# A change to a kernel

A Trainium2 kernel in Tile. Each change is traced through the code before it is run; then its result is given, and at the end why.

## The inputs

From the reference program:

~~~python
D_MODEL = 1024
BATCH = 1
SEQ = 4096
DEPTH = 2
N_HEADS = 16
N_KV_HEADS = 4
HEAD_DIM = 64
GROUP = N_HEADS // N_KV_HEADS
ATTN_WIDTH = N_HEADS * HEAD_DIM
KV_WIDTH = N_KV_HEADS * HEAD_DIM
WINDOW = 128
BLOCK = 128
ATTN_IN = 2 * ATTN_WIDTH + 2 * KV_WIDTH
POOL_WIDTH = D_MODEL
POOL_WINDOWS = (2, 4, 8, 16)
N_POOL_GROUPS = len(POOL_WINDOWS)
POOL_GC = POOL_WIDTH // N_POOL_GROUPS
POOL_IN = 2 * POOL_WIDTH
N_MIXERS = 2
N_A = (DEPTH + 1) // 2
N_B = DEPTH // 2
EPS = 1e-6
kernel_name = "hybrid_swa_sink_multiscale_pool"
_drawn_inputs = setup_inputs
def setup_inputs(seed: int = 0) -> dict:
    key = jax.random.key(seed)
    ks = jax.random.split(key, 12)
    out_scale = 1.0 / math.sqrt(2.0 * DEPTH)
    x = jax.random.normal(ks[0], (BATCH, SEQ, D_MODEL), jnp.float32)
    norm_g = 1.0 + 0.05 * jax.random.normal(ks[1], (DEPTH, D_MODEL), jnp.float32)
    attn_w_in = jax.random.normal(ks[2], (N_A, D_MODEL, ATTN_IN), jnp.float32) * D_MODEL ** -0.5
    attn_sinks = 0.5 * jax.random.normal(ks[3], (N_A, N_HEADS), jnp.float32)
    attn_w_out = jax.random.normal(ks[4], (N_A, ATTN_WIDTH, D_MODEL), jnp.float32) * ATTN_WIDTH ** -0.5 * out_scale
    pool_w_in = jax.random.normal(ks[5], (N_B, D_MODEL, POOL_IN), jnp.float32) * D_MODEL ** -0.5
    pool_w_mix = jax.random.normal(ks[6], (N_B, N_POOL_GROUPS, POOL_GC, POOL_GC), jnp.float32) * POOL_GC ** -0.5
    pool_scale = 1.0 + 0.1 * jax.random.normal(ks[7], (N_B, POOL_WIDTH), jnp.float32)
    pool_w_out = jax.random.normal(ks[8], (N_B, POOL_WIDTH, D_MODEL), jnp.float32) * POOL_WIDTH ** -0.5 * out_scale
    final_g = 1.0 + 0.05 * jax.random.normal(ks[9], (D_MODEL,), jnp.float32)
    return {"x": x, "norm_g": norm_g, "attn_w_in": attn_w_in, "attn_sinks": attn_sinks,
            "attn_w_out": attn_w_out, "pool_w_in": pool_w_in, "pool_w_mix": pool_w_mix,
            "pool_scale": pool_scale, "pool_w_out": pool_w_out, "final_g": final_g}
def setup_inputs(seed=0):
    import zlib
    import numpy as np
    out = dict(_drawn_inputs(seed))
    spreads = {}
    factors = {'norm_g': 2.839, 'attn_sinks': 31.392}
    for name, (base, spread) in spreads.items():
        noise = np.random.default_rng([zlib.crc32(name.encode()), seed]).standard_normal(out[name].shape)
        drawn = base * np.exp(spread * noise) if base else spread * noise
        out[name] = __import__('jax').numpy.asarray(drawn.astype(out[name].dtype))
    for name, factor in factors.items():
        out[name] = (out[name] * factor).astype(out[name].dtype)
    return out
~~~

## The kernel

This version passes the check below.

~~~python
from contextlib import ExitStack
import concourse.bass as bass
import concourse.tile as tile
from concourse import mybir
from concourse._compat import with_exitstack
from concourse.masks import make_identity
F32 = mybir.dt.float32
F32R = mybir.dt.float32r
I8 = mybir.dt.int8
AF = mybir.ActivationFunctionType
ALU = mybir.AluOpType
AX = mybir.AxisListType
PSUM = bass.MemoryType.PSUM
DRAM = bass.MemoryType.DRAM
S = 4096
D = 1024
NH = 16
G = 512
NG = S // G
NB = G // 128
NK = D // 128
UC = 256
NKV = 4
WINDOWS = (2, 4, 8, 16)
EPS = 1e-6
SCALE = 0.125
HUGE = -1.0e38
def f32(ap):
    return ap.bitcast(F32)
@with_exitstack
def trunk_kernel(ctx, tc, x_rows, x_q, ng, w_a_in, sinks, w_a_out, wu_t, wmix, pscale, w_b_z, w_b_out, fing, out):
    nc = tc.nc
    E = ctx.enter_context
    const = E(tc.tile_pool(name="const", bufs=1))
    dram = E(tc.tile_pool(name="dram", bufs=1, space=DRAM))
    hp = E(tc.tile_pool(name="hp", bufs=1))
    wp = E(tc.tile_pool(name="wp", bufs=1))
    sp = E(tc.tile_pool(name="sp", bufs=1))
    psum = E(tc.tile_pool(name="psum", bufs=1, space=PSUM))
    x1 = [dram.tile([4, 128, NB, UC], F32, name=f"x1_{g}") for g in range(NG)]
    wum = [dram.tile([128, NK, UC], F32, name=f"wum_{j}") for j in range(4)]
    ident = const.tile([128, 128], F32, name="ident")
    make_identity(nc, ident)
    ng_sb = const.tile([128, 2, NK], F32, name="ng_sb")
    nc.sync.dma_start(ng_sb, ng)
    nsink = const.tile([128, NH], F32, name="nsink")
    nc.sync.dma_start(nsink, sinks.partition_broadcast(128))
    sink = const.tile([128, NH], F32, name="sink")
    nc.vector.tensor_copy(sink, nsink)
    nc.vector.tensor_scalar(nsink, sink, -1.0, None, op0=ALU.mult)
    mhalf = const.tile([128, NB], F32, name="mhalf")
    nc.vector.memset(mhalf, -0.5)
    neg = const.tile([128, 1], F32, name="neg")
    nc.vector.memset(neg, HUGE)
    one8 = const.tile([128, 4, 128], I8, name="one8")
    nc.gpsimd.memset(one8, 1)
    mask = const.tile([128, 4, 128], I8, name="mask")
    nc.gpsimd.affine_select(out=mask, in_=one8, pattern=[[0, 4], [1, 128]], compare_op=ALU.is_ge,
                            fill=0.0, base=-1, channel_multiplier=-1)
    ucar = const.tile([128, 4, 2, 16], F32, name="ucar")
    nc.vector.memset(ucar, 0.0)
    cfix = const.tile([128, 4, 16], F32, name="cfix")
    nc.vector.memset(cfix, 1.0)
    for j, w in enumerate(WINDOWS):
        for t in range(w - 1):
            nc.gpsimd.memset(cfix[:, j, t:t + 1], float(w) / (t + 1))
    kt = sp.tile([128, NKV, 2, 128 + G], F32R, tag="kt", name="kt")
    vt = sp.tile([128, NB + 1, NKV, 128], F32R, tag="vt", name="vt")
    pool_tiles = {}
    nc.vector.memset(kt[:, :, :, 0:128].bitcast(F32), 0.0)
    nc.vector.memset(vt[:, 0].bitcast(F32), 0.0)
    def mm_tile(name):
        return psum.tile([128, 2, 512], F32, tag="mm", bufs=2, name=name)
    def pt_tile(name):
        return psum.tile([128, 512], F32, tag="pt", bufs=2, name=name)
    a_t = {}
    def a_tile(j, s):
        a_t[j] = sp.tile([128, 2, 2 * G], F32R, tag=f"a{j}", name=f"a{j}_{s}")
        return a_t[j]
    def split_sb(dst_hi, dst_lo, src, lo_engine=None):
        nc.scalar.copy(dst_hi, src)
        (lo_engine or nc.vector).tensor_sub(dst_lo, src, f32(dst_hi))
    events = []
    def at(t, fn, *args):
        events.append((t, len(events), fn, args))
    wtiles = {}
    wraws = {}
    def w_load(U, src, hf):
        t = wp.tile([128, 4, UC], F32, tag="wraw", bufs=3, name=f"wraw{U}_{hf}")
        nc.sync.dma_start(t, src[:, 4 * hf:4 * hf + 4, :])
        wraws[U, hf] = t
    def w_split(U, hf):
        raw = wraws.pop((U, hf))
        t = wp.tile([128, 2, 4, UC], F32R, tag="w", bufs=4, name=f"w{U}_{hf}")
        split_sb(t[:, 0], t[:, 1], raw)
        wtiles[U, hf] = t
    xns = {}
    hts = {}
    def xn_load(s):
        for b in range(NB):
            t = sp.tile([128, D], F32, tag="xn", bufs=NB, name=f"xn{s}_{b}")
            if s < NG:
                r = s * G + b * 128
                nc.sync.dma_start(t, x_rows[r:r + 128, :])
            else:
                nc.sync.dma_start(t.rearrange("p (n c) -> p n c", n=4), x1[s - NG].rearrange("n p b c -> b p n c")[b])
            xns[s, b] = t
    def rstd_of(mv, name):
        ms = const.tile([128, NB], F32, tag="ms", bufs=2, name=f"ms_{name}")
        rs = const.tile([128, NB], F32, tag="rs", bufs=2, name=f"rs_{name}")
        nc.vector.tensor_mul(ms, mv[:, :, 0], mv[:, :, 0])
        nc.vector.scalar_tensor_tensor(ms, ms, EPS, mv[:, :, 1], op0=ALU.add, op1=ALU.add)
        nc.gpsimd.tensor_tensor(rs, ms, mhalf, op=ALU.pow)
        return rs
    mvs = {}
    def xn_stats(s, b):
        if b == 0:
            mvs[s] = const.tile([128, NB, 2], F32, tag="mv", bufs=2, name=f"mv{s}")
        st = const.tile([128, 2, 6], F32, tag="st", bufs=2, name=f"st{s}_{b}")
        for i in range(2):
            nc.vector.bn_stats(st[:, i], xns[s, b][:, 512 * i:512 * i + 512])
        nc.vector.bn_aggr(mvs[s][:, b], st)
        if b == NB - 1:
            rs = rstd_of(mvs.pop(s), f"n{s}")
            for c in range(NB):
                nc.vector.tensor_scalar(xns[s, c], xns[s, c], rs[:, c:c + 1], None, op0=ALU.mult)
    def h_chunk(s, k):
        p = pt_tile(f"xT{s}_{k}")
        for b in range(NB):
            nc.tensor.transpose(p[:, 128 * b:128 * b + 128], xns[s, b][:, 128 * k:128 * k + 128], ident)
        h = hp.tile([128, 2, G], F32R, tag="h", bufs=NK, name=f"h{s}_{k}")
        g = ng_sb[:, s // NG, k:k + 1]
        nc.scalar.activation(h[:, 0], p, AF.Copy, scale=g)
        nc.vector.scalar_tensor_tensor(h[:, 1], p, g, f32(h[:, 0]), op0=ALU.mult, op1=ALU.subtract)
        hts[s, k] = h
    PASSES = ((0, 0), (0, 1), (1, 0))
    acc = {}
    def in_piece(U, s, k):
        if k == 0:
            acc[U] = mm_tile(f"mm{U}")
        ps, w, h = acc[U], wtiles[U, k // 4], hts[s, k]
        for c in range(2):
            for i, (wl, hl) in enumerate(PASSES):
                nc.tensor.matmul(ps[:, c], w[:, wl, k % 4, 128 * c:128 * c + 128], h[:, hl],
                                 start=(k == 0 and i == 0), stop=(k == NK - 1 and i == 2))
    def tok_piece(U, s, lhs, i8):
        if i8 == 0:
            acc[U] = mm_tile(f"mm{U}")
        ps = acc[U].rearrange("p a (b c) -> p (a b) c", b=2)
        b = i8 // 2
        for k in range(4 * (i8 % 2), 4 * (i8 % 2) + 4):
            for i, (wl, hl) in enumerate(PASSES):
                nc.tensor.matmul(ps[:, b], lhs(k, hl, b), wtiles[U, k // 4][:, wl, k % 4],
                                 start=(k == 0 and i == 0), stop=(k == NK - 1 and i == 2))
    def h_lhs(s):
        return lambda k, hl, b: hts[s, k][:, hl, 128 * b:128 * b + 128]
    def a_lhs(k, hl, b):
        o = (k % 2) * G + 128 * b
        return a_t[k // 2][:, hl, o:o + 128]
    qs = {}
    def ev_k(U, s):
        ps = acc.pop(U)
        if s > 0:
            for hl in range(2):
                nc.gpsimd.tensor_scalar(kt[:, :, hl, 0:128], f32(kt[:, :, hl, G:G + 128]), 1.0, 1.0, op0=ALU.mult, op1=ALU.mult)
        for j in range(NKV):
            r = 64 * (j % 2)
            src = ps[r:r + 64, j // 2]
            for d in (r, 64 - r):
                nc.scalar.copy(kt[d:d + 64, j, 0, 128:], src)
            for d in (r, 64 - r):
                nc.vector.tensor_sub(kt[d:d + 64, j, 1, 128:], src, f32(kt[r:r + 64, j, 0, 128:]))
    def ev_q(U, s, j):
        ps = acc.pop(U)
        q = sp.tile([128, 4, G], F32R, tag="q", bufs=2, name=f"q{s}_{j}")
        for h in range(4):
            r = 64 * (h % 2)
            src = ps[r:r + 64, h // 2]
            nc.scalar.copy(q[r:r + 64, h], src)
            nc.vector.tensor_sub(q[64 - r:128 - r, h], src, f32(q[r:r + 64, h]))
        qs[s, j] = q
    def ev_v(U, s):
        ps = acc.pop(U)
        if s > 0:
            nc.gpsimd.tensor_scalar(vt[:, 0], f32(vt[:, NB]), 1.0, 1.0, op0=ALU.mult, op1=ALU.mult)
        for c in range(NB):
            src = ps.rearrange("p a (b j d) -> p (a b) j d", b=2, j=NKV)[:, c]
            nc.scalar.copy(vt[:, 1 + c, :, 0:64], src)
            nc.vector.tensor_sub(vt[:, 1 + c, :, 64:128], src, f32(vt[:, 1 + c, :, 0:64]))
    szs = {}
    def ev_z(U, s, j):
        ps = acc.pop(U)
        sz = sp.tile([128, 2, G], F32, tag="sz", bufs=1, name=f"sz{s}_{j}")
        for c in range(2):
            th = sp.tile([128, G], F32, tag="th", bufs=2, name=f"th{s}_{j}_{c}")
            nc.scalar.activation(th, ps[:, c], AF.Tanh, scale=0.5)
            nc.vector.scalar_tensor_tensor(sz[:, c], th, 1.0, ps[:, c], op0=ALU.add, op1=ALU.mult)
        szs[s, j] = sz
    def gate(s, j, o):
        sz = szs.pop((s, j)).rearrange("p c t -> p (c t)")
        nc.vector.scalar_tensor_tensor(sz, o.rearrange("p c t -> p (c t)"), 0.5, sz, op0=ALU.mult, op1=ALU.mult)
        a = a_tile(j, s)
        split_sb(a[:, 0], a[:, 1], sz)
    its = {}
    obufs = {}
    def it_scores(s, j, b):
        ps = psum.tile([128, 4, 256], F32, tag="s", bufs=1, name=f"s{s}_{j}_{b}")
        for h in range(4):
            for hl in range(2):
                nc.tensor.matmul(ps[:, h], qs[s, j][:, h, 128 * b:128 * b + 128], kt[:, j, hl, 128 * b:128 * b + 256],
                                 start=(hl == 0), stop=(hl == 1))
        sc = ps[:, :, 128:256]
        if s == 0 and b == 0:
            nc.vector.copy_predicated(sc, mask, neg.unsqueeze(2).to_broadcast([128, 4, 128]))
        else:
            nc.vector.copy_predicated(sc, mask, ps[:, :, 0:128])
        mx = const.tile([128, 4], F32, tag="mx", bufs=2, name=f"mx{s}_{j}_{b}")
        nm = const.tile([128, 4], F32, tag="nm", bufs=2, name=f"nm{s}_{j}_{b}")
        es = const.tile([128, 4], F32, tag="es", bufs=2, name=f"es{s}_{j}_{b}")
        sm = const.tile([128, 4], F32, tag="sm", bufs=2, name=f"sm{s}_{j}_{b}")
        nc.vector.tensor_reduce(mx, sc, axis=AX.X, op=ALU.max)
        nc.vector.scalar_tensor_tensor(nm, mx, -SCALE, nsink[:, 4 * j:4 * j + 4], op0=ALU.mult, op1=ALU.min)
        P = sp.tile([128, 4, 128], F32, tag="P", bufs=2, name=f"P{s}_{j}_{b}")
        for h in range(4):
            nc.scalar.activation(P[:, h], sc[:, h], AF.Exp, bias=nm[:, h:h + 1], scale=SCALE, accum_out=sm[:, h:h + 1])
        nc.vector.tensor_add(es, nm, sink[:, 4 * j:4 * j + 4])
        nc.scalar.activation(es, es, AF.Exp)
        nc.vector.tensor_add(sm, sm, es)
        nc.vector.reciprocal(sm, sm)
        nc.gpsimd.tensor_mul(P, P, sm.unsqueeze(2).to_broadcast([128, 4, 128]))
        its[s, j, b] = P
    def it_turn(s, j, b):
        P = its.pop((s, j, b))
        p = pt_tile(f"pT{s}_{j}_{b}")
        for h in range(4):
            nc.tensor.transpose(p[:, 128 * h:128 * h + 128], P[:, h], ident)
        tp = sp.tile([128, 2, 4, 128], F32R, tag="tp", bufs=1, name=f"tp{s}_{j}_{b}")
        tq = sp.tile([128, 2, 4, 128], F32R, tag="tq", bufs=1, name=f"tq{s}_{j}_{b}")
        pv = p.rearrange("p (h q) -> p h q", h=4)
        nc.scalar.copy(tp[:, 0], pv)
        nc.vector.tensor_sub(tp[:, 1], pv, f32(tp[:, 0]))
        tpf, tqf = (t.rearrange("p l h q -> p (l h) q") for t in (tp, tq))
        nc.gpsimd.affine_select(out=tqf, in_=f32(tpf), pattern=[[0, 8], [1, 128]], compare_op=ALU.is_ge,
                                fill=0.0, base=0, channel_multiplier=-1)
        if not (s == 0 and b == 0):
            nc.gpsimd.affine_select(out=tpf, in_=f32(tpf), pattern=[[0, 8], [-1, 128]], compare_op=ALU.is_ge,
                                    fill=0.0, base=-1, channel_multiplier=1)
        its[s, j, b] = (tp, tq)
    def it_pv(s, j, b):
        tp, tq = its.pop((s, j, b))
        if b == 0:
            obufs[s, j] = sp.tile([128, 2, G], F32, tag="o", bufs=3, name=f"o{s}_{j}")
        o = obufs[s, j]
        po = pt_tile(f"po{s}_{j}_{b}")
        parts = [(tq, b + 1)] if s == 0 and b == 0 else [(tp, b), (tq, b + 1)]
        n = 2 * len(parts)
        i = 0
        for t, slot in parts:
            for hl in range(2):
                nc.tensor.matmul(po, vt[:, slot, j], t[:, hl].rearrange("p h q -> p (h q)"), start=(i == 0), stop=(i == n - 1))
                i += 1
        pv = po.rearrange("p (c r q) -> p c r q", c=2, r=2)
        tmp = sp.tile([128, 2, 128], F32, tag="tmp", bufs=2, name=f"tmp{s}_{j}_{b}")
        for r in range(2):
            d, e = 64 * r, 64 - 64 * r
            nc.scalar.copy(tmp[d:d + 64], pv[e:e + 64, :, r])
            nc.vector.tensor_add(o[d:d + 64, :, 128 * b:128 * b + 128], pv[d:d + 64, :, r], tmp[d:d + 64])
    def gate_a(s, j):
        gate(s, j, obufs.pop((s, j)))
    us = {}
    def ev_u(U, s, j):
        ps = acc.pop(U)
        first = s == NG
        u = sp.tile([128, 2, G + 16], F32, tag="q", bufs=2, name=f"u{s}_{j}")
        nc.scalar.copy(u[:, :, 0:16], ucar[:, j])
        nc.scalar.copy(u[:, :, 16:], ps)
        nc.scalar.copy(ucar[:, j], u[:, :, G:G + 16])
        if "sums" not in pool_tiles:
            pool_tiles["sums"] = sp.tile([128, 2, 2, G + 16], F32, tag="vt", name="sums")
        tmps = [pool_tiles["sums"][:, i] for i in range(2)]
        w = WINDOWS[j]
        src, step, lo, i = u, 1, 0, 0
        while step < w:
            dst = tmps[i]
            lo += step
            nc.vector.tensor_add(dst[:, :, lo:], src[:, :, lo:], src[:, :, lo - step:G + 16 - step])
            src, step, i = dst, 2 * step, 1 - i
        if first:
            nc.vector.tensor_mul(src[:, :, 16:32], src[:, :, 16:32], cfix[:, j].unsqueeze(1).to_broadcast([128, 2, 16]))
        p = sp.tile([128, 2, G], F32, tag="o", bufs=3, name=f"p{s}_{j}")
        nc.vector.scalar_tensor_tensor(p, src[:, :, 16:], 1.0 / w, u[:, :, 16:], op0=ALU.mult, op1=ALU.subtract)
        us[s, j] = p
    def gate_b(s, j):
        gate(s, j, us.pop((s, j)))
    ress = {}
    rslot = [0]
    def res_load(s, n):
        if s < NG:
            t = sp.tile([128, NB, UC], F32, tag="res", bufs=2, name=f"res{s}_{n}")
            nc.sync.dma_start(t, x_q[s, n])
        else:
            i = rslot[0] % 5
            rslot[0] += 1
            if "res" not in pool_tiles:
                pool_tiles["res"] = sp.tile([128, 5, NB, UC], F32, tag="kt", name="resb")
            t = pool_tiles["res"][:, i]
            nc.sync.dma_start(t, x1[s - NG][n])
        ress[s, n] = t
    fst = {}
    def ev_o(U, s, n):
        ps = acc.pop(U).rearrange("p a (b c) -> p (a b) c", b=2)
        t = ress[s, n]
        nc.vector.tensor_add(t, t, ps)
        if s < NG:
            nc.sync.dma_start(x1[s][n], t)
            del ress[s, n]
            return
        if n == 0:
            fst[s] = const.tile([128, NB, 4, 6], F32, tag="fst", bufs=2, name=f"fst{s}")
        for b in range(NB):
            nc.vector.bn_stats(fst[s][:, b, n], t[:, b])
        if n < 3:
            return
        mv = const.tile([128, NB, 2], F32, tag="mv", bufs=2, name=f"fmv{s}")
        for b in range(NB):
            nc.vector.bn_aggr(mv[:, b], fst[s][:, b])
        rs = rstd_of(mv, f"f{s}")
        for m in range(4):
            t = ress.pop((s, m))
            for b in range(NB):
                nc.vector.scalar_tensor_tensor(t[:, b], t[:, b], rs[:, b:b + 1], fgb[:, UC * m:UC * m + UC], op0=ALU.mult, op1=ALU.mult)
            nc.sync.dma_start(out[s - NG, m], t)
    fgb = const.tile([128, D], F32, name="fgb")
    def prep():
        nc.sync.dma_start(fgb, pscale.partition_broadcast(128))
        for g2 in range(2):
            raw = wp.tile([128, 4, UC], F32, tag="wraw", bufs=3, name=f"mixraw{g2}")
            nc.sync.dma_start(raw, wmix[:, 4 * g2:4 * g2 + 4])
            wm = wp.tile([128, 2, 4, UC], F32R, tag="w", bufs=4, name=f"mix{g2}")
            split_sb(wm[:, 0], wm[:, 1], raw)
            for gg in range(2):
                g = 2 * g2 + gg
                ut = []
                for c in range(2):
                    raw = wp.tile([128, 4, UC], F32, tag="wraw", bufs=3, name=f"uraw{g}_{c}")
                    raw = raw.rearrange("p a b -> p (a b)")
                    nc.sync.dma_start(raw, wu_t[g, c])
                    t = a_tile(2 * gg + c, f"prep{g}")
                    split_sb(t[:, 0], t[:, 1], raw)
                    ut.append(t)
                for hf in range(2):
                    ps = mm_tile(f"prep{g}_{hf}").rearrange("p a (b c) -> p (a b) c", b=2)
                    for kk in range(4):
                        k = 4 * hf + kk
                        i = 0
                        for c in range(2):
                            for ul, ml in PASSES:
                                nc.tensor.matmul(ps[:, kk], ut[c][:, ul, 128 * k:128 * k + 128], wm[:, ml, 2 * gg + c],
                                                 start=(i == 0), stop=(i == 5))
                                i += 1
                    st = sp.tile([128, NB, UC], F32, tag="res", bufs=2, name=f"wst{g}_{hf}")
                    nc.vector.tensor_mul(st, ps, fgb[:, UC * g:UC * g + UC].unsqueeze(1).to_broadcast([128, 4, UC]))
                    nc.sync.dma_start(wum[g][:, 4 * hf:4 * hf + 4, :], st)
    U = 0
    def unit(kind, s, j, t):
        nonlocal U
        u = U
        U += 1
        if kind == "out":
            src = (w_a_out if s < NG else w_b_out)[j]
        elif s < NG:
            src = w_a_in[{"q": j, "k": 4, "v": 5, "z": 6 + j}[kind]]
        else:
            src = wum[j] if kind == "u" else w_b_z[j]
        at(t - 2.0, w_load, u, src, 0)
        at(t - 1.5, w_load, u, src, 1)
        at(t - 0.9, w_split, u, 0)
        at(t - 0.4, w_split, u, 1)
        if kind == "out":
            at(t - 1.6, res_load, s, j)
        for i in range(8):
            if kind == "out":
                at(t + i / 8, tok_piece, u, s, a_lhs, i)
            elif kind == "v":
                at(t + i / 8, tok_piece, u, s, h_lhs(s), i)
            else:
                at(t + i / 8, in_piece, u, s, i)
        end = t + 0.999
        if kind == "k":
            at(end, ev_k, u, s)
        elif kind == "v":
            at(end, ev_v, u, s)
        elif kind == "out":
            at(end, ev_o, u, s, j)
        else:
            at(end, {"q": ev_q, "z": ev_z, "u": ev_u}[kind], u, s, j)
    base = 0.0
    at(-9, xn_load, 0)
    for b in range(NB):
        at(-8, xn_stats, 0, b)
    for k in range(NK):
        at(-7, h_chunk, 0, k)
    at(-6, prep)
    for s in range(2 * NG + 1):
        outs = [("out", n) for n in range(4)] if s > 0 else [None] * 4
        if s < NG:
            order = [("k", 0), ("q", 0), ("v", 0), outs[0], ("q", 1), outs[1], outs[2], ("q", 2), outs[3],
                     ("z", 0), ("q", 3), ("z", 1), ("z", 2), ("z", 3)]
        elif s < 2 * NG:
            order = [("u", 0)] + outs + [("z", 0), ("u", 1), ("z", 1), ("u", 2), ("z", 2), ("u", 3), ("z", 3)]
        else:
            order = outs
        order = [o for o in order if o]
        for i, (kind, j) in enumerate(order):
            unit(kind, s - 1 if kind == "out" else s, j, base + i)
        L = len(order)
        if s < NG:
            sc = ([2.2, 2.9, 3.6, 4.3, 5.2, 5.9, 6.6, 7.3, 8.2, 8.9, 9.6, 10.3, 11.2, 11.9, 12.6, 13.3] if s else
                  [2.2, 2.8, 3.4, 4.0, 4.6, 5.1, 5.7, 6.2, 6.8, 7.3, 7.9, 8.4, 8.9, 9.4, 9.9, 10.4])
            for i in range(16):
                j, b, t = i // 4, i % 4, base + sc[i]
                at(t, it_scores, s, j, b)
                at(t + 0.75, it_turn, s, j, b)
                at(t + 1.5, it_pv, s, j, b)
            for j in range(4):
                t = max(base + order.index(("z", j)) + 1.0, base + sc[4 * j + 3] + 1.5)
                at(t, gate_a, s, j)
        elif s < 2 * NG:
            for j in range(4):
                at(base + order.index(("z", j)) + 1.0, gate_b, s, j)
        if s + 1 < 2 * NG:
            at(base + 1.5, xn_load, s + 1)
            for b in range(NB):
                at(base + 3.0 + b, xn_stats, s + 1, b)
            for k in range(NK):
                at(base + L - 1 + (k + 1) / 8 + 0.01, h_chunk, s + 1, k)
        if s == 1:
            at(base, lambda: nc.sync.dma_start(fgb, fing.partition_broadcast(128)))
        base += L
    for t, _, fn, args in sorted(events, key=lambda e: e[:2]):
        fn(*args)
_INS = ["x_rows", "x_q", "ng", "w_a_in", "sinks", "w_a_out", "wu_t", "wmix", "pscale", "w_b_z", "w_b_out", "fing"]
def _layout(np, i):
    def units(w):
        return w.reshape(NK, 128, -1, UC).transpose(2, 1, 0, 3)
    x = i["x"][0]
    w_b = i["pool_w_in"][0]
    return {
        "x_rows": x,
        "x_q": x.reshape(NG, NB, 128, 4, UC).transpose(0, 3, 2, 1, 4),
        "ng": i["norm_g"].reshape(2, NK, 128).transpose(2, 0, 1),
        "w_a_in": units(i["attn_w_in"][0]),
        "sinks": i["attn_sinks"][0],
        "w_a_out": units(i["attn_w_out"][0]),
        "wu_t": w_b[:, :D].T.reshape(4, 2, 128, D),
        "wmix": i["pool_w_mix"][0].reshape(8, 128, UC).transpose(1, 0, 2),
        "pscale": i["pool_scale"][0],
        "w_b_z": units(w_b[:, D:]),
        "w_b_out": units(i["pool_w_out"][0]),
        "fing": i["final_g"],
    }
def kernel(**inputs):
    import numpy as np
    import concourse.bacc as bacc
    from concourse.bass_utils import run_bass_kernel_spmd
    laid = _layout(np, {k: np.asarray(v) for k, v in inputs.items()})
    nc = bacc.Bacc("TRN2", target_bir_lowering=False, num_devices=1, dynamic_dma_scratch_size=1024)
    arrays, args = {}, []
    for name in _INS:
        a = np.ascontiguousarray(laid[name])
        arrays[f"in_{name}"] = a
        args.append(nc.dram_tensor(f"in_{name}", a.shape, mybir.dt.from_np(a.dtype), kind="ExternalInput").ap())
    shape = (NG, 4, 128, NB, UC)
    args.append(nc.dram_tensor("out_0", shape, F32, kind="ExternalOutput").ap())
    with tile.TileContext(nc) as tc:
        trunk_kernel(tc, *args)
    r = run_bass_kernel_spmd(nc, [arrays], core_ids=[0])
    y = r.results[0]["out_0"].reshape(shape)
    return np.ascontiguousarray(y.transpose(0, 3, 2, 1, 4).reshape(1, S, D))
~~~

## The check

Each version is built for the chip and then run in the instruction-level simulator with its race detector on. The run must end, and the outputs must be finite and agree with the reference within bounds. A version can fail by a data race, a semaphore race, a deadlock, NaN or inf, wrong values, a read of memory that it has not written, or a refusal by the build. The simulator fills memory that was never written with NaN and refuses most reads of bytes that still belong to an earlier tile. Tile gives a tile its slot at its first write; tiles of one tag take their slots in the order in which the code first writes them, while other ready work may be reordered; a deadlock over slots is found when the kernel is built.

## Change 1, to the kernel above

~~~diff
--- before.py
+++ after.py
@@ -28,7 +28,7 @@
 def f32(ap):
     return ap.bitcast(F32)
 @with_exitstack
-def trunk_kernel(ctx, tc, x_rows, x_q, ng, w_a_in, sinks, w_a_out, wu_t, wmix, pscale, w_b_z, w_b_out, fing, out):
+def trunk_kernel(ctx, tc, xt, ng, w_a_in, sinks, w_a_out, wu_t, wmix, pscale, w_b_z, w_b_out, fg, out):
     nc = tc.nc
     E = ctx.enter_context
     const = E(tc.tile_pool(name="const", bufs=1))
@@ -37,7 +37,8 @@
     wp = E(tc.tile_pool(name="wp", bufs=1))
     sp = E(tc.tile_pool(name="sp", bufs=1))
     psum = E(tc.tile_pool(name="psum", bufs=1, space=PSUM))
-    x1 = [dram.tile([4, 128, NB, UC], F32, name=f"x1_{g}") for g in range(NG)]
+    x1 = [dram.tile([4, 128, 2, G], F32, name=f"x1_{g}") for g in range(NG)]
+    rsd = [dram.tile([NB, 128], F32, name=f"rsd_{g}") for g in range(3 * NG)]
     wum = [dram.tile([128, NK, UC], F32, name=f"wum_{j}") for j in range(4)]
     ident = const.tile([128, 128], F32, name="ident")
     make_identity(nc, ident)
@@ -50,6 +51,10 @@
     nc.vector.tensor_scalar(nsink, sink, -1.0, None, op0=ALU.mult)
     mhalf = const.tile([128, NB], F32, name="mhalf")
     nc.vector.memset(mhalf, -0.5)
+    ones = const.tile([128, 1], F32, name="ones")
+    nc.vector.memset(ones, 1.0)
+    fg_sb = const.tile([128, NK], F32, name="fg_sb")
+    nc.sync.dma_start(fg_sb, fg)
     neg = const.tile([128, 1], F32, name="neg")
     nc.vector.memset(neg, HUGE)
     one8 = const.tile([128, 4, 128], I8, name="one8")
@@ -91,72 +96,83 @@
         wraws[U, hf] = t
     def w_split(U, hf):
         raw = wraws.pop((U, hf))
-        t = wp.tile([128, 2, 4, UC], F32R, tag="w", bufs=4, name=f"w{U}_{hf}")
+        t = wp.tile([128, 2, 4, UC], F32R, tag="w", bufs=3, name=f"w{U}_{hf}")
         split_sb(t[:, 0], t[:, 1], raw)
         wtiles[U, hf] = t
-    xns = {}
+    xts = {}
+    bcs = {}
+    sums = {}
     hts = {}
-    def xn_load(s):
+    def xt_load(s):
+        for n in range(4):
+            t = sp.tile([128, 2, G], F32, tag="xt", bufs=4, name=f"xt{s}_{n}")
+            nc.sync.dma_start(t, xt[s, n] if s < NG else x1[s - NG][n])
+            xts[s, n] = t
+    def square(key, n, t, engine):
+        if n == 0:
+            sums[key] = sp.tile([128, 2, G], F32, tag="sq", bufs=1, name=f"sq{key}")
+            nc.scalar.activation(sums[key], t, AF.Square)
+            return
+        q = sp.tile([128, 2, G], F32, tag="sr", bufs=1, name=f"sr{key}_{n}")
+        nc.scalar.activation(q, t, AF.Square)
+        engine.tensor_add(sums[key], sums[key], q)
+        if n == 3:
+            engine.tensor_add(sums[key][:, 0], sums[key][:, 0], sums[key][:, 1])
+    def rstd(key, near=False):
+        sq = sums.pop(key)
+        p = pt_tile(f"ms{key}")
         for b in range(NB):
-            t = sp.tile([128, D], F32, tag="xn", bufs=NB, name=f"xn{s}_{b}")
-            if s < NG:
-                r = s * G + b * 128
-                nc.sync.dma_start(t, x_rows[r:r + 128, :])
-            else:
-                nc.sync.dma_start(t.rearrange("p (n c) -> p n c", n=4), x1[s - NG].rearrange("n p b c -> b p n c")[b])
-            xns[s, b] = t
-    def rstd_of(mv, name):
-        ms = const.tile([128, NB], F32, tag="ms", bufs=2, name=f"ms_{name}")
-        rs = const.tile([128, NB], F32, tag="rs", bufs=2, name=f"rs_{name}")
-        nc.vector.tensor_mul(ms, mv[:, :, 0], mv[:, :, 0])
-        nc.vector.scalar_tensor_tensor(ms, ms, EPS, mv[:, :, 1], op0=ALU.add, op1=ALU.add)
+            nc.tensor.matmul(p[:, b:b + 1], sq[:, 0, 128 * b:128 * b + 128], ones, start=True, stop=True)
+        ms = const.tile([128, NB], F32, tag="ms", bufs=2, name=f"ms_{key}")
+        rs = const.tile([128, NB], F32, tag="rs", bufs=2, name=f"rs_{key}")
+        nc.vector.tensor_scalar(ms, p[:, 0:NB], 1.0 / D, EPS, op0=ALU.mult, op1=ALU.add)
         nc.gpsimd.tensor_tensor(rs, ms, mhalf, op=ALU.pow)
-        return rs
-    mvs = {}
-    def xn_stats(s, b):
-        if b == 0:
-            mvs[s] = const.tile([128, NB, 2], F32, tag="mv", bufs=2, name=f"mv{s}")
-        st = const.tile([128, 2, 6], F32, tag="st", bufs=2, name=f"st{s}_{b}")
-        for i in range(2):
-            nc.vector.bn_stats(st[:, i], xns[s, b][:, 512 * i:512 * i + 512])
-        nc.vector.bn_aggr(mvs[s][:, b], st)
-        if b == NB - 1:
-            rs = rstd_of(mvs.pop(s), f"n{s}")
-            for c in range(NB):
-                nc.vector.tensor_scalar(xns[s, c], xns[s, c], rs[:, c:c + 1], None, op0=ALU.mult)
+        if near:
+            p = pt_tile(f"bc{key}")
+            for b in range(NB):
+                nc.tensor.matmul(p[:, 128 * b:128 * b + 128], rs[:, b:b + 1].to_broadcast([128, 128]), ident, start=True, stop=True)
+            bcs[key] = p
+            return
+        p = pt_tile(f"rT{key}")
+        nc.tensor.transpose(p[0:NB, 0:128], rs, ident)
+        rt = const.tile([NB, 128], F32, tag="rt", bufs=2, name=f"rt_{key}")
+        nc.vector.tensor_copy(rt, p[0:NB, 0:128])
+        nc.sync.dma_start(rsd[key], rt)
+        bc = sp.tile([128, G], F32, tag="bc", bufs=1, name=f"bc{key}")
+        nc.sync.dma_start(bc, rsd[key].rearrange("b p -> (b p)").partition_broadcast(128))
+        bcs[key] = bc
+    def x_square(s, n):
+        square(s, n, xts[s, n], nc.vector if s == 0 else nc.gpsimd)
+    def x_scale(s, k):
+        t = xts[s, k // 2][:, k % 2]
+        nc.vector.scalar_tensor_tensor(t, t, ng_sb[:, s // NG, k:k + 1], bcs[s], op0=ALU.mult, op1=ALU.mult)
     def h_chunk(s, k):
-        p = pt_tile(f"xT{s}_{k}")
-        for b in range(NB):
-            nc.tensor.transpose(p[:, 128 * b:128 * b + 128], xns[s, b][:, 128 * k:128 * k + 128], ident)
         h = hp.tile([128, 2, G], F32R, tag="h", bufs=NK, name=f"h{s}_{k}")
-        g = ng_sb[:, s // NG, k:k + 1]
-        nc.scalar.activation(h[:, 0], p, AF.Copy, scale=g)
-        nc.vector.scalar_tensor_tensor(h[:, 1], p, g, f32(h[:, 0]), op0=ALU.mult, op1=ALU.subtract)
+        split_sb(h[:, 0], h[:, 1], xts[s, k // 2][:, k % 2])
         hts[s, k] = h
     PASSES = ((0, 0), (0, 1), (1, 0))
     acc = {}
-    def in_piece(U, s, k):
+    def in_piece(U, k, rhs):
         if k == 0:
             acc[U] = mm_tile(f"mm{U}")
-        ps, w, h = acc[U], wtiles[U, k // 4], hts[s, k]
+        ps, w = acc[U], wtiles[U, k // 4]
         for c in range(2):
             for i, (wl, hl) in enumerate(PASSES):
-                nc.tensor.matmul(ps[:, c], w[:, wl, k % 4, 128 * c:128 * c + 128], h[:, hl],
+                nc.tensor.matmul(ps[:, c], w[:, wl, k % 4, 128 * c:128 * c + 128], rhs(k, hl),
                                  start=(k == 0 and i == 0), stop=(k == NK - 1 and i == 2))
-    def tok_piece(U, s, lhs, i8):
+    def v_piece(U, s, i8):
         if i8 == 0:
             acc[U] = mm_tile(f"mm{U}")
         ps = acc[U].rearrange("p a (b c) -> p (a b) c", b=2)
         b = i8 // 2
         for k in range(4 * (i8 % 2), 4 * (i8 % 2) + 4):
             for i, (wl, hl) in enumerate(PASSES):
-                nc.tensor.matmul(ps[:, b], lhs(k, hl, b), wtiles[U, k // 4][:, wl, k % 4],
+                nc.tensor.matmul(ps[:, b], hts[s, k][:, hl, 128 * b:128 * b + 128], wtiles[U, k // 4][:, wl, k % 4],
                                  start=(k == 0 and i == 0), stop=(k == NK - 1 and i == 2))
-    def h_lhs(s):
-        return lambda k, hl, b: hts[s, k][:, hl, 128 * b:128 * b + 128]
-    def a_lhs(k, hl, b):
-        o = (k % 2) * G + 128 * b
-        return a_t[k // 2][:, hl, o:o + 128]
+    def h_rhs(s):
+        return lambda k, hl: hts[s, k][:, hl]
+    def a_rhs(k, hl):
+        return a_t[k // 2][:, hl, (k % 2) * G:(k % 2) * G + G]
     qs = {}
     def ev_k(U, s):
         ps = acc.pop(U)
@@ -296,47 +312,41 @@
     rslot = [0]
     def res_load(s, n):
         if s < NG:
-            t = sp.tile([128, NB, UC], F32, tag="res", bufs=2, name=f"res{s}_{n}")
-            nc.sync.dma_start(t, x_q[s, n])
+            t = sp.tile([128, 2, G], F32, tag="res", bufs=2, name=f"res{s}_{n}")
+            nc.sync.dma_start(t, xt[s, n])
         else:
             i = rslot[0] % 5
             rslot[0] += 1
             if "res" not in pool_tiles:
-                pool_tiles["res"] = sp.tile([128, 5, NB, UC], F32, tag="kt", name="resb")
+                pool_tiles["res"] = sp.tile([128, 5, 2, G], F32, tag="kt", name="resb")
             t = pool_tiles["res"][:, i]
             nc.sync.dma_start(t, x1[s - NG][n])
         ress[s, n] = t
-    fst = {}
     def ev_o(U, s, n):
-        ps = acc.pop(U).rearrange("p a (b c) -> p (a b) c", b=2)
+        ps = acc.pop(U)
         t = ress[s, n]
         nc.vector.tensor_add(t, t, ps)
         if s < NG:
             nc.sync.dma_start(x1[s][n], t)
             del ress[s, n]
             return
-        if n == 0:
-            fst[s] = const.tile([128, NB, 4, 6], F32, tag="fst", bufs=2, name=f"fst{s}")
-        for b in range(NB):
-            nc.vector.bn_stats(fst[s][:, b, n], t[:, b])
-        if n < 3:
-            return
-        mv = const.tile([128, NB, 2], F32, tag="mv", bufs=2, name=f"fmv{s}")
-        for b in range(NB):
-            nc.vector.bn_aggr(mv[:, b], fst[s][:, b])
-        rs = rstd_of(mv, f"f{s}")
-        for m in range(4):
-            t = ress.pop((s, m))
-            for b in range(NB):
-                nc.vector.scalar_tensor_tensor(t[:, b], t[:, b], rs[:, b:b + 1], fgb[:, UC * m:UC * m + UC], op0=ALU.mult, op1=ALU.mult)
-            nc.sync.dma_start(out[s - NG, m], t)
-    fgb = const.tile([128, D], F32, name="fgb")
+        last = s == 2 * NG - 1
+        square(NG + s, n, t, nc.vector if last else nc.gpsimd)
+        if n == 3:
+            rstd(NG + s, near=last)
+            bc = bcs.pop(NG + s)
+            for k in range(NK):
+                t = ress[s, k // 2][:, k % 2]
+                nc.vector.scalar_tensor_tensor(t, t, fg_sb[:, k:k + 1], bc, op0=ALU.mult, op1=ALU.mult)
+                if k % 2:
+                    nc.sync.dma_start(out[s - NG, k // 2], ress.pop((s, k // 2)))
     def prep():
+        fgb = sp.tile([128, D], F32, tag="o", bufs=3, name="pscale")
         nc.sync.dma_start(fgb, pscale.partition_broadcast(128))
         for g2 in range(2):
             raw = wp.tile([128, 4, UC], F32, tag="wraw", bufs=3, name=f"mixraw{g2}")
             nc.sync.dma_start(raw, wmix[:, 4 * g2:4 * g2 + 4])
-            wm = wp.tile([128, 2, 4, UC], F32R, tag="w", bufs=4, name=f"mix{g2}")
+            wm = wp.tile([128, 2, 4, UC], F32R, tag="w", bufs=3, name=f"mix{g2}")
             split_sb(wm[:, 0], wm[:, 1], raw)
             for gg in range(2):
                 g = 2 * g2 + gg
@@ -358,7 +368,7 @@
                                 nc.tensor.matmul(ps[:, kk], ut[c][:, ul, 128 * k:128 * k + 128], wm[:, ml, 2 * gg + c],
                                                  start=(i == 0), stop=(i == 5))
                                 i += 1
-                    st = sp.tile([128, NB, UC], F32, tag="res", bufs=2, name=f"wst{g}_{hf}")
+                    st = sp.tile([128, 4, UC], F32, tag="res", bufs=2, name=f"wst{g}_{hf}")
                     nc.vector.tensor_mul(st, ps, fgb[:, UC * g:UC * g + UC].unsqueeze(1).to_broadcast([128, 4, UC]))
                     nc.sync.dma_start(wum[g][:, 4 * hf:4 * hf + 4, :], st)
     U = 0
@@ -380,11 +390,11 @@
             at(t - 1.6, res_load, s, j)
         for i in range(8):
             if kind == "out":
-                at(t + i / 8, tok_piece, u, s, a_lhs, i)
+                at(t + i / 8, in_piece, u, i, a_rhs)
             elif kind == "v":
-                at(t + i / 8, tok_piece, u, s, h_lhs(s), i)
+                at(t + i / 8, v_piece, u, s, i)
             else:
-                at(t + i / 8, in_piece, u, s, i)
+                at(t + i / 8, in_piece, u, i, h_rhs(s))
         end = t + 0.999
         if kind == "k":
             at(end, ev_k, u, s)
@@ -395,10 +405,12 @@
         else:
             at(end, {"q": ev_q, "z": ev_z, "u": ev_u}[kind], u, s, j)
     base = 0.0
-    at(-9, xn_load, 0)
-    for b in range(NB):
-        at(-8, xn_stats, 0, b)
+    at(-9, xt_load, 0)
+    for n in range(4):
+        at(-8, x_square, 0, n)
+    at(-7, rstd, 0)
     for k in range(NK):
+        at(-7, x_scale, 0, k)
         at(-7, h_chunk, 0, k)
     at(-6, prep)
     for s in range(2 * NG + 1):
@@ -429,25 +441,24 @@
             for j in range(4):
                 at(base + order.index(("z", j)) + 1.0, gate_b, s, j)
         if s + 1 < 2 * NG:
-            at(base + 1.5, xn_load, s + 1)
-            for b in range(NB):
-                at(base + 3.0 + b, xn_stats, s + 1, b)
+            at(base + 1.5, xt_load, s + 1)
+            for n in range(4):
+                at(base + 3.0 + n, x_square, s + 1, n)
+            at(base + 7.2, rstd, s + 1)
             for k in range(NK):
+                at(base + L - 2.5 + k / 8, x_scale, s + 1, k)
                 at(base + L - 1 + (k + 1) / 8 + 0.01, h_chunk, s + 1, k)
-        if s == 1:
-            at(base, lambda: nc.sync.dma_start(fgb, fing.partition_broadcast(128)))
         base += L
     for t, _, fn, args in sorted(events, key=lambda e: e[:2]):
         fn(*args)
-_INS = ["x_rows", "x_q", "ng", "w_a_in", "sinks", "w_a_out", "wu_t", "wmix", "pscale", "w_b_z", "w_b_out", "fing"]
+_INS = ["xt", "ng", "w_a_in", "sinks", "w_a_out", "wu_t", "wmix", "pscale", "w_b_z", "w_b_out", "fg"]
 def _layout(np, i):
     def units(w):
         return w.reshape(NK, 128, -1, UC).transpose(2, 1, 0, 3)
     x = i["x"][0]
     w_b = i["pool_w_in"][0]
     return {
-        "x_rows": x,
-        "x_q": x.reshape(NG, NB, 128, 4, UC).transpose(0, 3, 2, 1, 4),
+        "xt": x.T.reshape(4, 2, 128, NG, G).transpose(3, 0, 2, 1, 4),
         "ng": i["norm_g"].reshape(2, NK, 128).transpose(2, 0, 1),
         "w_a_in": units(i["attn_w_in"][0]),
         "sinks": i["attn_sinks"][0],
@@ -457,7 +468,7 @@
         "pscale": i["pool_scale"][0],
         "w_b_z": units(w_b[:, D:]),
         "w_b_out": units(i["pool_w_out"][0]),
-        "fing": i["final_g"],
+        "fg": i["final_g"].reshape(NK, 128).T,
     }
 def kernel(**inputs):
     import numpy as np
@@ -470,10 +481,10 @@
         a = np.ascontiguousarray(laid[name])
         arrays[f"in_{name}"] = a
         args.append(nc.dram_tensor(f"in_{name}", a.shape, mybir.dt.from_np(a.dtype), kind="ExternalInput").ap())
-    shape = (NG, 4, 128, NB, UC)
+    shape = (NG, 4, 128, 2, G)
     args.append(nc.dram_tensor("out_0", shape, F32, kind="ExternalOutput").ap())
     with tile.TileContext(nc) as tc:
         trunk_kernel(tc, *args)
     r = run_bass_kernel_spmd(nc, [arrays], core_ids=[0])
     y = r.results[0]["out_0"].reshape(shape)
-    return np.ascontiguousarray(y.transpose(0, 3, 2, 1, 4).reshape(1, S, D))
+    return np.ascontiguousarray(y.transpose(0, 4, 1, 3, 2).reshape(1, S, D))
~~~

### Trace

1. The hunks in order.
- Signature: `x_rows`, `x_q` become `xt`; `fing` becomes `fg`.
- DRAM: `x1` tiles become `[4,128,2,G]`; 24 tiles `rsd` `[NB,128]` are added.
- Constants: `ones` and `fg_sb` `[128,NK]` are added.
- `w_split`: tag `w` goes from 4 to 3 slots.
- `xn_load`, `rstd_of` and `xn_stats` give way to `xt_load`, `square`, `rstd`, `x_square`, `x_scale`. Tags: `xt` (4), `sq` (1), `sr` (1), `bc` (1), `rt` (2), plus `pt` banks.
- `h_chunk` splits directly from `xts`. `in_piece` takes `rhs`; `tok_piece` becomes `v_piece`; `h_rhs` and `a_rhs` are new.
- `res_load`, `ev_o`: residual shapes are transposed; final norm uses `square`, `rstd` and `fg_sb`.
- `prep`: `fgb` is taken from tag `o`, mix weights from `w` with 3 slots.
- Schedule: out units use `in_piece`; `x_square` sits at base+3.0+n, `rstd` at base+7.2, `x_scale` at base+L-2.5+k/8; the `fing` load is removed.
- Host layouts and the output transpose change.

2. Layout. `x.T.reshape(4, 2, 128, NG, G).transpose(3, 0, 2, 1, 4)` gives `[group, n, p, c, t]`, channel 256n+128c+p. Chunk k=2n+c is `xts[s, k // 2][:, k % 2]`, matching `ng_sb[:, layer, k]` and `fg_sb` from `reshape(NK, 128).T`. The output transpose (0,4,1,3,2) gives group, t, n, c, p, which is token then channel. Correct.

3. Out projection. In `in_piece` the stationary operand is a weight `[128 channels, 128 columns]` and the moving one is `a_t[k // 2][:, hl, (k % 2) * G:...]`, 512 tokens. `ps[:, c]` is one 2 KiB bank holding column 128c+p by token, the shape of `t` in `ev_o`. The start flag is set once per bank at k=0, i=0. This closes.

4. Are the `rstd` operands legal, and does `start=True` per column harm earlier columns? The Trainium skill (PSUM) says `first_mm` clears bits over the bank and not data; each column here is a single-matmul group, so nothing accumulates afterwards. `sq[:, 0, ...]` by `ones` sums 128 partitions per token, and `tensor_scalar` applies 1/D and EPS. The gpsimd `pow` reads only SBUF. The transpose of `rs` `[128,4]` fills `p[0:4, 0:128]`, which is exactly what is copied. In the near branch, out[m,n] = sum over k of rs[k]*ident[k,n] = rs[n]. Values are right.

5. `rsd` indices: norm keys are 0..15, final keys NG+s for s=8..15 are 16..23, and the list has 24 entries. The write `nc.sync.dma_start(rsd[key], rt)` precedes the broadcast read of the same DRAM tile, a tracked dependency whose wait Tile adds. Flattening b,p gives token order. `x1[0]` is complete in group 1, long before group 7 loads it for s=8. Closed.

6. Space. Per partition: `w` -8192, `fgb` -4096, `fst` -768, old `mv`/`st` -160; `sq` +4096, `sr` +4096, `bc` +2048, `rt` +1024, `ones`/`fg_sb` +36. `xt` equals old `xn` at 16384. The net is -1916 bytes, so the SBUF footprint does not grow. The `pt` and `mm` tags keep their banks.

7. Do three `w` slots cycle? For unit u both halves are held, and u+1's first half takes the third slot at t+0.1. Its second half, at t+0.6, needs u's first half free. `in_piece` last reads that at t+0.375. `v_piece` reads it until i8=6, t+0.75; those matmuls need only u's two halves and `hts`, all already written. The wait drains. In `prep` each `wm` lives through its own g2, with the next one in another slot. No cycle.

8. `xt` and `bc` lifetimes. `xt_load(s+1)` at base+1.5 follows `h_chunk(s,k)`, which finished before base. `bc` for s+1 is written after 7.2 and read until about L-1.6; the final-norm `bc` is written and read at 4.999. These do not interleave. `pscale` in tag `o` is finished in `prep`, before any `o` of group 0.

9. `sq` has one slot and two users. Do their lives overlap? In groups 0 to 8 the out units have s-1 < NG and `ev_o` returns before `square`; the only user is `x_square`. Those groups close: n=0 writes `sq`, n=1..3 pass through `sr`, `rstd` ends it.

10. Group s=9 has `order = [("u", 0)] + outs + ...`, so out n starts at base+1+n and `ev_o(…, 8, n)` runs at base+1.999+n. Its key is 16. `x_square(10, n)` runs at base+3.0+n with key 10. The sorted calls:
- 1.999: key 16 n=0, first write of `sq16`.
- 2.999: key 16 n=1, `sr16_1`, add into `sq16`.
- 3.0: key 10 n=0, first write of `sq10`.
- 3.999: key 16 n=2, `sr16_2`.
- 4.0: key 10 n=1, `sr10_1`, add into `sq10`.
- 4.999: key 16 n=3, `sr16_3`, adds into `sq16`, then `rstd` reads it.
- 5.0: key 10 n=2, `sr10_2`.

11. Can reordering rescue this? `sq10` needs the only `sq` slot, free once `sq16` has its last access in `rstd` at 4.999. That access needs `engine.tensor_add(sums[key], sums[key], q)` for key 16, n=3, which needs `sr16_3`. Tag `sr` has one slot and is first written in code order, so `sr16_3` comes after `sr10_1` and needs its release. The sole reader of `sr10_1` is the add into `sums[10]`, which is `sq10`; it cannot run before `nc.scalar.activation(sums[key], t, AF.Square)` has written `sq10`. So `sq10` waits for `sq16`, which waits for `sr16_3`, which waits for `sr10_1`, which waits for `sq10`. The circle is closed.

12. Would holding back only the `sq10` activation avoid it? That lets `sr16_2` pass, since its add touches only `sq16`. It does not help at `sr10_1`: its place before `sr16_3` is fixed by tag order. The engine choice does not matter, because the edges are data and slots, not queue order. The circle is independent of timing.

13. Remaining places. Group 15 has no `x_square`, since s+1 < 2*NG is false there, and group 16 only outs; neither interleaves. Groups 10 to 14 repeat the circle. In group 9 the residual ring of 5 holds 4 for s=8, and the next group's loads come after `ress.pop`, so it adds nothing.

14. Weighing: arithmetic, layouts, legality and space close. The one fault is the pair of single-slot tags `sq` and `sr` shared by final norm 8 and input norm 10. It is met while slots are scheduled, before any value can be computed, and it is certain on every schedule. The forecast is a deadlock over slots, found when the kernel is built.

Verdict before the run: it deadlocks (chance of passing: 3 in 100).

### Result

The version deadlocked.

~~~text
DeadlockException: Deadlock detected!
Tile xt11_0_16710 (needed by I-16711, InstDMACopy from kernel.py::109) is waiting for a slot of tag 'xt' of pool 'sp' (bufs=4); all of that tag's slots are held by xt10_0_15808, xt10_1_15810, xt10_2_15812, xt10_3_15814.
Tile sq10_15913 (needed by I-15914, InstActivation from kernel.py::114) is waiting for a slot of tag 'sq' of pool 'sp' (bufs=1); all of that tag's slots are held by sq16_15838.
Tile sr16_3_16032 (needed by I-16033, InstActivation from kernel.py::117) is waiting for a slot of tag 'sr' of pool 'sp' (bufs=1); all of that tag's slots are held by sr10_1_15978.
Tile u10_2_17255 (needed by I-17256, InstTensorCopy from kernel.py::291) is waiting for a slot of tag 'q' of pool 'sp' (bufs=2); all of that tag's slots are held by u10_0_16664, u10_1_17102.
Tile w133_1_16643 (needed by I-16644, InstTensorCopy from kernel.py::86) is waiting for a slot of tag 'w' of pool 'wp' (bufs=3); all of that tag's slots are held by w132_0_16518, w132_1_16560, w133_0_16613.
Tile wraw135_0_16678 (needed by I-16679, InstDMACopy from kernel.py::95) is waiting for a slot of tag 'wraw' of pool 'wp' (bufs=3); all of that tag's slots are held by wraw133_1_16555, wraw134_0_16608, wraw134_1_16641.
If the tiles on a line above must be live at the same time, raise bufs= for their tag or give some of them another tag.
  line 486, in kernel: with tile.TileContext(nc) as tc:
~~~

## Trying a fix

Steps 10 and 11 found this circle: `sq10` waits for the slot of `sq16`, while `sr16_3` waits for that of `sr10_1`. Both norms keep one slot per tag, so a repair must finish key 16 before key 10 starts; moving `x_square` does so without space.

~~~diff
--- before.py
+++ after.py
@@ -444,5 +444,5 @@
             at(base + 1.5, xt_load, s + 1)
             for n in range(4):
-                at(base + 3.0 + n, x_square, s + 1, n)
+                at(base + 5.0 + n / 2, x_square, s + 1, n)
             at(base + 7.2, rstd, s + 1)
             for k in range(NK):
~~~

The input squares now run at base+5.0, 5.5, 6.0 and 6.5, after the final norm's last call at 4.999 and before `rstd` at 7.2. The uses of `sq` and `sr` then form two separate runs in every group, and `x_scale` still follows at 7.5 or later. No tile grows. The risk left is a fault hidden in the final norm, such as the broadcast stationary operand of the near branch, which no run has checked; that weighs little. Chance of passing: 88 in 100.

The patched version passed the check.

The run confirms that finishing key 16 before key 10 starts removes the deadlock and hides no second fault in the simulator; the patched version was not run on a chip. The patch cures the fault for the check. It also moves the squares in groups 0 to 8, where no such clash exists. The try is too strict where it says that a repair must finish key 16 before key 10 starts. With the same slots it is enough that `sr10_1` is first written after `sr16_3`: `sq10` may then wait, since key 16 needs nothing from key 10. The two separate runs exist only in groups 9 to 14; every other group has one user of `sq` and `sr`.

## Why change 1 failed

The deciding rule is the check's: a slot is given at first write, and tiles of one tag are first written in code order.

Before the change, `xn_stats` kept its partial results in `mv`, with two slots, and `st`, while the final norm had its own tag `fst`. It took `mv` only inside the call with n=3 and finished with it there, so neither norm held a tile that the other needed to go on.

On a chip. The build stops while the instructions are being ordered, so no program exists and nothing reaches a chip.

The trace in hindsight. The forecast of a deadlock was right. Steps 10 and 11 decided it: they listed the calls of s=9 in time order and then followed the one-slot tags.

Step 8 has a false detail: `h_chunk(s,k)` "finished before base". With k=7 its time is L-1+1+0.01, so it falls at the next base+0.01, still before `xt_load` at base+1.5.

The failing build does not test the values, layouts or the `rsd` round trip of steps 2 to 5. The pass of the patched version supports them in the simulator, since only the times of `x_square` differ. That pass also supports the three-slot `w` argument of step 7.

To carry over. When two streams share tags whose slots can all be taken at once, list their first writes in sorted event order and check whether one stream's accumulator can be waiting while its temporary holds the slot the other stream needs to finish.
